# A change to a kernel

A Trainium2 kernel in raw Bass. Each change is traced through the code before it is run; then its result is given, and at the end why.

## The inputs

From the reference program:

~~~python
D_MODEL = 1024
BATCH = 1
SEQ = 512
DEPTH = 1
D_MIX = D_MODEL
C_CONV = D_MIX // 2
C_POOL = D_MIX - C_CONV
CONV_HEADS = 8
CONV_WIDTH = 31
POOL_WINDOWS = (2, 4, 8, 16)
N_POOL_GROUPS = len(POOL_WINDOWS)
POOL_GROUP = C_POOL // N_POOL_GROUPS
D_IN = 2 * C_CONV + C_POOL
D_FF = ((8 * D_MODEL // 3 + 255) // 256) * 256
RMS_EPS = 1e-6
LN_EPS = 1e-5
DEPTH_2 = 2
CHUNK = 64
Q_BLOCK = 128
N_A_LAYERS = DEPTH_2 // 2
N_B_LAYERS = DEPTH_2 - N_A_LAYERS
HEAD_DIM = 64
FOX_HEADS = D_MODEL // HEAD_DIM
DIFF_HEADS = D_MODEL // (2 * HEAD_DIM)
DIFF_V_DIM = 2 * HEAD_DIM
D_FF_2 = 2816
CONV_WIDTH_2 = 3
ROPE_THETA = 10000.0
RMS_EPS_2 = 1e-5
DN_ALPHA = (2 * DEPTH_2) ** 0.25
DN_BETA = (8 * DEPTH_2) ** -0.25
_drawn_inputs = setup_inputs
def setup_inputs(seed=0):
    out = dict(first_inputs(seed))
    for name, value in second_inputs(seed + 1).items():
        if name != "x":
            out[name + "_2"] = value
    return out
def setup_inputs(seed=0):
    import zlib
    import numpy as np
    out = dict(_drawn_inputs(seed))
    spreads = {}
    factors = {'b_in': 5.846, 'ln_b': 5.491, 'b_subln_g_2': 8.0, 'ffn_conv_b_2': 6.331}
    for name, (base, spread) in spreads.items():
        noise = np.random.default_rng([zlib.crc32(name.encode()), seed]).standard_normal(out[name].shape)
        drawn = base * np.exp(spread * noise) if base else spread * noise
        out[name] = __import__('jax').numpy.asarray(drawn.astype(out[name].dtype))
    for name, factor in factors.items():
        out[name] = (out[name] * factor).astype(out[name].dtype)
    return out
~~~

## The kernel

This version passes the check below. Parts that the changes do not touch are left out, as marked.

~~~python
from contextlib import ExitStack, contextmanager
import numpy as np
import concourse.bass as bass
from concourse import mybir
P = 128
S = 512
D = 1024
DT = D // P
QT = S // P
C_CONV = 512
CT = C_CONV // P
TAPS = 31
# ... lines 13 to 16 left out
HEAD = 64
FOX_HEADS = D // HEAD
CHUNK = 64
KEYS = S - P
# ... lines 21 to 24 left out
UNITS = DT
# ... lines 26 to 35 left out
OPEN = 1
RAW = 2
# ... lines 38 to 41 left out
STAGES = {}
_item, _turn = 0, DT
for _name, _n, _t in (("in", 12, 12), ("out", 8, 8), ("gu0", 2 * FT, 2 * FT), ("down0", 8 * len(DOWN), 8),
                      ("qkv1", 4 * UNITS, 4 * UNITS), ("out1", 8, 8), ("gu1", 2 * FT, 2 * FT),
                      ("down1", 8 * len(DOWN), 8), ("qkv2", 4 * UNITS, 4 * UNITS), ("out2", 8, 8),
                      ("gu2", 2 * FT, 2 * FT), ("down2", 8 * len(DOWN), 8)):
    STAGES[_name] = (_item, _turn)
    _item, _turn = _item + _n, _turn + _t
IN_ORDER = [("gate", 0), ("value", 0), ("pool", 0), ("pool", 1), ("gate", 1), ("value", 1),
            ("gate", 3), ("value", 3), ("gate", 2), ("value", 2), ("pool", 2), ("pool", 3)]
PE_TILE = 3
# ... lines 53 to 59 stand in the diff
CENTRED = [NORMS.index(x) for x in ("conv", "out1", "down1", "out2", "down2")]
ENDS = ["out", "down0", "out1", "down1", "out2", "down2"]
TAIL = {x: (6, 7) if x[0] == "o" else (7,) for x in ENDS}
TAIL_BASE = {x: sum(len(TAIL[y]) for y in ENDS[:i]) for i, x in enumerate(ENDS)}
SUM_BASE = {x: DT + sum(DT - len(TAIL[y]) for y in ENDS[:i]) for i, x in enumerate(ENDS)}
# ... lines 65 to 81 left out
class Nth:
    def __init__(self, base, it=0, per=0):
        if isinstance(it, int):
            base, it, per = base + it * per, 0, 0
        self.base, self.it, self.per = base, it, per
    def __add__(self, k):
        return Nth(self.base + k, self.it, self.per)
    def times(self, m, k=0):
        return Nth(self.base * m + k, self.it, self.per * m)
    def n(self, k=0):
        return self.base + k if isinstance(self.it, int) else self.it * self.per + (self.base + k)
    def slot(self, size):
        assert self.per % size == 0
        return self.base % size
    def round(self, size, k=0):
        if isinstance(self.it, int):
            return self.base // size + k
        assert self.per % size == 0
        return self.it * (self.per // size) + (self.base // size + k)
class Chain:
    def __init__(self, eng, sem):
        self.eng, self.sem, self.count, self.it, self.per = eng, sem, 0, None, 0
# ... lines 104 to 111 left out
    def link(self, ins):
        self.did(ins)
        self.sync()
    @contextmanager
    def loop(self, times, per, first=0):
# ... lines 117 to 121 left out
        self.count, self.it = start + per * (times - first), None
def two_blocks(nc, A, out):
    ctx = ExitStack()
    with ctx:
# ... lines 126 to 129 left out
        def sem(name):
            return ctx.enter_context(nc.semaphore(name))
        def sems(name, n):
            return [sem(f"{name}{i}") for i in range(n)]
        xres = sb("xres", [P, DT, S])
        XH = sb("XH", [P, DT, S], F32R)
        XL = sb("XL", [P, DT, S], F32R)
        raw = sb("raw", [P, RAW, DT, P])
# ... lines 138 to 144 left out
        work = sb("work", [P, 6, S])
# ... lines 146 to 153 left out
        first = ExitStack()
# ... lines 155 to 182 left out
        PTH = sb("PTH", [P, 2, QT * KEYS + S - P], F32R, stack=att)
        PTL = sb("PTL", [P, 2, QT * KEYS + S - P], F32R, stack=att)
# ... lines 185 to 188 left out
        wf, wf_h, wf_l = (x.rearrange("p (k h) -> p k h", h=FOX_HEADS)
                          for x in (pmap[:, 0, 0:DT * FOX_HEADS], PTH[:, 0, 0:DT * FOX_HEADS], PTL[:, 0, 0:DT * FOX_HEADS]))
        QX = sb("QX", [P, 2, 2, S], F32R, stack=fox)
        QB = sb("QB", [P, 2, 2, S], F32R, stack=fox)
        KX = sb("KX", [P, 2, S], F32R, stack=fox)
        KB = sb("KB", [P, 2, S], F32R, stack=fox)
        fox.close()
# ... lines 196 to 207 stand in the diff
        CC = work[:, 5, :].bitcast(F32R)
        gate_z, gate_e, gate_one = (pmap[0:FOX_HEADS, i, :] for i in (1, 2, 3))
        part_h = [work[:, 1 + j, :].bitcast(F32R) for j in range(2)]
        part_l = [work[:, 3 + j, :].bitcast(F32R) for j in range(2)]
# ... lines 212 to 215 left out
        bank = [pb("bank0"), pb("bank1")]
        sc = [pb("score0"), pb("score1")]
        tb = [pb("turned0"), pb("turned1")]
        ob = [pb("attended0"), pb("attended1")]
# ... lines 220 to 225 stand in the diff
        par_in = sem("par_in")
        small_in = sem("small_in")
        wf_in = sem("wf_in")
        rope_in = sem("rope_in")
        w_landed = sems("w_landed", RAW)
        first_map = sem("first_map")
        w_hi = sem("w_hi")
        w_lo = sem("w_lo")
        item_done = sem("item_done")
        bank_read = sems("bank_read", 2)
        consts = sem("consts")
        turned_x = sem("turned_x")
        turned_par = sem("turned_par")
# ... lines 239 to 269 left out
        h_lo = sems("h_lo", 2)
        g_act = sem("g_act")
        ff_lin = sems("ff_lin", 2)
        gate_done = sem("gate_done")
        gate_a, gate_b = sem("gate_a"), sem("gate_b")
        bias_ones = sem("bias_ones")
        q_packed, k_packed = sem("q_packed"), sem("k_packed")
# ... lines 277 to 282 stand in the diff
        qk_hi = sem("qk_hi")
        qk_lo = sem("qk_lo")
        s_done = sems("s_done", 2)
        mx = sems("mx", 2)
        ex = sems("ex", 2)
        pn = sems("pn", 2)
        t_done = sems("t_done", 2)
        pt_h, pt_l = sems("pt_h", 2), sems("pt_l", 2)
        o_done = sems("o_done", 2)
        o_hi = sem("o_hi")
        o_read = sems("o_read", 2)
# ... lines 294 to 297 left out
        y_copied = sems("y_copied", 2)
# ... lines 299 to 315 left out
        kv_w, b_q, b_out = cols(A["kv_w_2"]), cols(A["b_w_q_2"][0]), cols(A["b_w_out_2"][0])
        ff_in = [cols(A["ffn_w_in_2"][i]) for i in range(2)]
        downs = [cols(A["w_down"][0])] + [cols(A["ffn_w_out_2"][i]) for i in range(2)]
        def down_part(i):
            t, j = divmod(i, 4)
            sizes = LAST_DOWN if t == DT - 1 else DOWN
            return sum(sizes[:j]), sizes[j]
        def halves(kt):
# ... lines 324 to 329 stand in the diff
            return (y_copied[1], (n - 3) // 2) if n in (5, 7) else (y_copied[0], min(n, 5 if n == 6 else n) + 1)
        def at(u):
            return bass.ds(u.n(), 1)
        def weave_units(Fori, part):
            part(Nth(0), None)
            part(Nth(1), Nth(0))
            with Fori(0, (UNITS - 2) // 2) as it:
                for j in range(2):
                    part(Nth(2 + j, it, 2), Nth(1 + j, it, 2))
            part(None, Nth(UNITS - 1))
        block = ctx.enter_context(nc.Block())
        @block.sync
        def _(sp):
            def load(g, src, kt=DT):
                if not (isinstance(g.it, int) and g.base < RAW):
                    sp.wait_ge(w_lo, g.times(2).n(2 * (1 - RAW)))
                sp.dma_start(raw[:, g.slot(RAW), 0:kt, 0:src.shape[2]], src).then_inc(w_landed[g.slot(RAW)], 16)
            def stage(name, times, per, source):
                with sp.Fori(0, times) as it:
                    for j in range(per):
                        load(Nth(STAGES[name][0] + j, it, per), *source(it, j))
            xv = A["x"][0].rearrange("(q p) d -> p q d", p=P)
            for i in range(X_LOADS):
                c = slice(i * D // X_LOADS, (i + 1) * D // X_LOADS)
                sp.dma_start(xin[:, :, c], xv[:, :, c]).then_inc(x_in[i], 16)
# ... lines 355 to 358 left out
            def rows(i, r, src, signal):
                n = src.shape[0]
                sp.dma_start(prow[r:r + n, i, :], src).then_inc(signal, 16)
            load_in(0)
            load_in(1)
            for name, (r, n) in ROWS0.items():
                src = A[name]
                if len(src.shape) == 1:
                    src = src.rearrange("(t p) -> t p", p=P)
                else:
                    src = src.rearrange("l (t p) -> (l t) p", p=P)
# ... lines 370 to 379 left out
            sp.dma_start(wpool[:, :, :], A["w_pool"][0].rearrange("i g h -> g i h")).then_inc(small_in, 16)
            for n in range(4, 12):
                load_in(n)
            def tiles(w, first=0):
                def source(it, j):
                    return (w[:, :, bass.ds(it * 4 * P + (first + j) * P, P)],)
                return source
# ... lines 387 to 390 left out
            def down(name, w):
                def source(it, j):
                    k0, kt = down_part(j)
                    return (w[:, k0:k0 + kt, bass.ds(it * 2 * P + j // 4 * P, P)], kt)
                stage(name, DT // 2 - 1, 8, source)
                for i in range(4 * (DT - 2), 4 * DT):
                    k0, kt = down_part(i)
                    load(Nth(STAGES[name][0] + i), w[:, k0:k0 + kt, i // 4 * P:(i // 4 + 1) * P], kt)
# ... lines 399 to 420 stand in the diff
                    sp.wait_ge(bias_ones, 1)
                sp.wait_ge(bank_read[0], turn // 2 + 1)
                for e in range(2):
                    r = slice(HEAD * e, HEAD * e + HEAD)
                    sp.dma_start(QX[0:HEAD, u % 2, e, :].bitcast(F32), part_h[0][r, :].bitcast(F32)).then_inc(q_packed, 16)
                    sp.dma_start(QX[HEAD:P, u % 2, e, :].bitcast(F32), part_l[0][r, :].bitcast(F32)).then_inc(q_packed, 16)
                    sp.dma_start(QB[0:HEAD, u % 2, e, :].bitcast(F32), part_h[0][r, :].bitcast(F32)).then_inc(q_packed, 16)
            def pack_k(u):
                turn = STAGES["qkv1"][1] + 4 * u + 1
                if u:
                    for c in range(2):
                        sp.wait_ge(s_done[c], 4 * u)
                sp.wait_ge(bank_read[1], turn // 2 + 1)
                for e in range(2):
                    r = slice(HEAD * e, HEAD * e + HEAD)
                    sp.dma_start(KX[0:HEAD, e, :].bitcast(F32), part_l[1][r, :].bitcast(F32)).then_inc(k_packed, 16)
                    sp.dma_start(KX[HEAD:P, e, :].bitcast(F32), part_h[1][r, :].bitcast(F32)).then_inc(k_packed, 16)
                    sp.dma_start(KB[0:HEAD, e, :].bitcast(F32), part_h[1][r, :].bitcast(F32)).then_inc(k_packed, 16)
                if u:
                    pack_bias(u)
            def pack_bias(u):
                if u == 0:
                    sp.wait_ge(cc_ready, 2)
                for e in range(2):
                    for lo in range(2):
                        h = 32 * lo + 2 * u + e
                        sp.dma_start(KB[HEAD + lo:HEAD + lo + 1, e, :].bitcast(F32), CC[h:h + 1, :].bitcast(F32)).then_inc(k_packed, 16)
            def fox_load(u, j):
                g = Nth(STAGES["qkv1"][0] + 4 * u + j)
                c = j if j < 2 else 2
                src = a_in[:, :, c * D + u * P:c * D + (u + 1) * P]
# ... lines 452 to 455 left out
            for n in range(4 * UNITS + 8):
# ... lines 457 to 459 left out
                if 0 <= u < UNITS and j == 1:
# ... lines 461 to 463 left out
                if n < 4 * UNITS:
                    fox_load(*divmod(n, 4))
                else:
                    c = n - 4 * UNITS
# ... lines 468 to 475 stand in the diff
            for n in range(2 * QT):
                q, half = divmod(n, 2)
                sp.wait_ge(*y_ready(n))
                sp.dma_start(ov[:, q, half * S:(half + 1) * S], yout[:, n, :]).then_inc(y_out, 16)
            sp.wait_ge(y_out, 16 * 2 * QT)
        @block.gpsimd
        def _(pool):
            own = Chain(pool, gv)
            def low(g, kt=DT):
                s = g.slot(SLOTS)
                for half in range(2):
                    ks = halves(kt)[half]
                    pool.wait_ge(w_hi, g.times(2).n(half + 1))
                    pool.tensor_tensor(WL[:, s, ks, :], raw[:, g.slot(RAW), ks, :], WH[:, s, ks, :].bitcast(F32),
                                       ALU.subtract).then_inc(w_lo, 1)
# ... lines 491 to 493 left out
            pool.affine_select(out=identr[:, :], in_=ident[:, :], compare_op=ALU.not_equal, fill=1.0,
                               base=0, pattern=[[-1, P]], channel_multiplier=1).then_inc(consts, 1)
# ... lines 496 to 505 left out
            pool.affine_select(out=masks[:, 0, :], in_=masks[:, 0, :].bitcast(F32), compare_op=ALU.is_ge, fill=MASKED,
                               base=0, pattern=[[-1, P]], channel_multiplier=1).then_inc(consts, 1)
            pool.memset(masks[0:CHUNK, 1, CHUNK:P].bitcast(F32), MASKED).then_inc(consts, 1)
            for n, q in enumerate(slots):
                pool.memset(small[:, 64 + n:65 + n], 0.0).then_inc(q, OPEN)
            def lows_of_halves(m, follower):
                for h in range(2):
                    c = slice(h * HALF, (h + 1) * HALF)
                    for t in range(DT):
                        i = DT * h + t
                        pool.wait_ge(x_top, half_tile(m, h, t) + 1)
                        src = pairs_of[i // 2 % 3][:, i % 2, :] if m == 1 else xres[:, t, c]
# ... lines 518 to 525 left out
            def pooled(i):
# ... lines 527 to 529 left out
                src, d, side = ppad[:, i, :], 1, 0
                while d < w:
                    dst = psums[:, side, :]
                    own.link(pool.tensor_tensor(dst[:, PAD:], src[:, PAD:], src[:, PAD - d:PAD + S - d], ALU.add))
                    src, d, side = dst, 2 * d, 1 - side
# ... lines 535 to 575 left out
            def lows_of_hidden(name, layer):
                with pool.Fori(0, FT // 2) as it:
                    for j in range(2):
# ... lines 579 to 583 left out
                        pool.tensor_tensor(HL[:, bass.ds(it * 2 + j, 1), :], hid[:, j:j + 1, :],
                                           HH[:, bass.ds(it * 2 + j, 1), :].bitcast(F32), ALU.subtract).then_inc(h_lo[j], 1)
# ... lines 586 to 597 left out
            with pool.Fori(1, UNITS) as it:
                for j in range(4):
                    low(Nth(STAGES["qkv1"][0] + j + 2, it, 4), (UNIT[2:] + UNIT[:2])[j])
            lows("out1")
            lows_of_halves(3, "gu1")
            lows_of_hidden("gu1", 1)
            lows_of_down("down1")
            lows_of_halves(4, "qkv2")
            def sub_low(u):
# ... lines 607 to 612 stand in the diff
                        low(iu.times(4, STAGES["qkv2"][0] + j + 3), (UNIT[3:] + UNIT[:3])[j])
                    elif au is not None and iu is not None:
                        low(iu.times(4, STAGES["qkv2"][0] + j + 2), (UNIT[2:] + UNIT[:2])[j])
# ... lines 616 to 621 stand in the diff
            weave_units(pool.Fori, unit_lows)
            sub_low(Nth(UNITS - 1))
            lows("out2")
            lows_of_halves(5, "gu2")
            lows_of_hidden("gu2", 2)
            lows_of_down("down2", True)
        @block.tensor
        def _(pe):
# ... lines 630 to 633 left out
            def step(g, b, hi, lo, k0, k, kt, start, stop):
                if k == 0:
                    pe.wait_ge(w_lo, g.times(2).n(1))
                if k == kt - kt // 2:
                    pe.wait_ge(w_lo, g.times(2).n(2))
                s = g.slot(SLOTS)
                mm = product(banks[b][:, :], WH[:, s, k, :], WL[:, s, k, :], hi[:, k0 + k, :], lo[:, k0 + k, :],
                             start and k == 0, stop and k == kt - 1)
                if k == kt - 1:
                    mm.then_inc(item_done, 1)
# ... lines 644 to 646 left out
            def bank_free(u):
                pe.wait_ge(bank_read[u.slot(2)], u.round(2))
            def two_items(name, ready, order=tuple(range(DT))):
                g, u = STAGES[name]
                for k in order:
                    ready(k)
                    for j in range(2):
                        if k == order[0]:
                            bank_free(Nth(u + j))
                            pe.wait_ge(w_lo, 2 * (g + j + 1))
# ... lines 657 to 666 left out
            def stage(name, hi=XH, lo=XL):
                m = 1 + ENDS.index(name)
                for j in range(2, DT - 2):
                    whole(name, j, per=DT, x=(hi, lo))
                for b in range(2):
                    bank_free(Nth(STAGES[name][1] + DT - 2 + b))
                    half_item(name, DT - 2 + b, b, hi, lo, 0, DT, 0).then_inc(half_done, 1)
                half_item(name, DT - 2, 0, hi, lo, 0, DT, 1).then_inc(item_done, 1)
                half_stats(m, 0)
                half_item(name, DT - 1, 1, hi, lo, 0, DT, 1, 0, 6)
                half_widen(m, 0)
                half_item(name, DT - 1, 1, hi, lo, 0, DT, 1, 6).then_inc(item_done, 1)
# ... lines 679 to 846 left out
            def unit_steps(name, u):
                turn0 = STAGES[name][1]
                item0 = STAGES[name][0]
                for tile in range(3):
                    for k in range(DT):
                        part, kk = (tile, k) if tile < 2 else (2 + k // 4, k % 4)
                        if k == 0:
                            bank_free(u.times(4, turn0 + tile))
                        step(u.times(4, item0 + part), tile % 2, XH, XL, k - kk, kk, UNIT[part],
                             part < 3, part != 2)
                        yield
            def unit_steps_fed(name, m):
                stage_in_halves(name, m)
                if name == "qkv1":
# ... lines 861 to 880 stand in the diff
                q, k = slice(i * P, (i + 1) * P), slice(0, (i + 1) * P)
                pe.wait_ge(ex[c], used.n() + OPEN)
                pe.matmul(sc[c][:, k], QX[:, slot, e, q], KX[:, e, k], start=True, stop=False)
                pe.matmul(sc[c][:, k], QB[0:HEAD + 2, slot, e, q], KB[0:HEAD + 2, e, k], start=False, stop=False)
                pe.matmul(sc[c][:, q], identr[:, :], masks[:, 0, :], start=False, stop=True).then_inc(s_done[c], 1)
            def turn_map(b, used, src, i):
                pe.wait_ge(pn[b], used.n(1))
                pe.wait_ge(pt_l[b], used.n() + OPEN)
# ... lines 889 to 891 left out
            def attend(e, slot, turn):
                pe.wait_ge(o_read[e], turn.n() + OPEN)
# ... lines 894 to 897 left out
            def weave(steps, slot_work, counts, lead=0):
                for _ in range(lead):
                    next(steps, None)
                for sl, count in enumerate(counts):
                    slot_work(sl)
                    for _ in range(count):
                        next(steps, None)
                for _ in steps:
                    pass
            def out_steps(name, ready, ks):
                g, u = STAGES[name]
                for k in ks:
                    ready(k)
                    for j in range(2):
                        if k == 0:
# ... lines 913 to 920 stand in the diff
                    if sl == 1 and not first_unit(u):
                        turn_v("qkv1", u)
                    if sl < 8:
                        if sl == 0:
                            pe.wait_ge(q_packed, u.times(16 * 6).n(16 * 6))
                            pe.wait_ge(k_packed, u.times(16 * 10).n(16 * 10))
                        score_packed(sl, u.times(4, sl // 2), slot, sl // 2)
# ... lines 928 to 930 left out
                    if sl >= 10:
                        e = sl - 10
                        pe.wait_ge(pt_l[e], u.times(4, 4).n() + OPEN)
                        pe.wait_ge(bank_read[1], u.times(4, STAGES["qkv1"][1] + 3).round(2, 1))
                        attend(e, slot, u)
                return work_of
            def fox_part(iu, au):
                if au is None:
                    unit_steps_fed("qkv1", 2)
                elif iu is None:
                    def ready(k):
                        for e in range(2):
                            pe.wait_ge(o_read[e], k + 1 + OPEN)
# ... lines 944 to 949 left out
                    weave(unit_steps("qkv1", iu), fox_slot(au), FIRST_FOX_STEPS, DT)
                else:
                    weave(unit_steps("qkv1", iu), fox_slot(au), FOX_STEPS)
            pe.wait_ge(consts, CONSTS)
            weave_units(pe.Fori, fox_part)
            stage("out1", OH, OL)
            gate_and_up("gu1", 3)
            down("down1", 1)
            def diff_slot(u):
                slot = u.slot(2)
                first = 4 * UNITS
                def work_of(sl):
                    if sl == 1 and first_unit(u):
                        pe.wait_ge(lam_a, 1)
# ... lines 964 to 980 stand in the diff
                            pe.wait_ge(pt_l[b], u.times(2, first + 2).n() + OPEN)
                        pe.wait_ge(bank_read[1], u.times(4, STAGES["qkv2"][1] + 3).round(2, 1))
                        attend(0, slot, u + UNITS)
                return work_of
            def mean_square(u):
                pe.wait_ge(sub_sq, u.n(1))
                pe.matmul(ob[1][:, :], ones[:, :], osq[:, :], start=True, stop=True).then_inc(sub_var, 1)
            def diff_part(iu, au):
                if au is None:
                    unit_steps_fed("qkv2", 4)
                elif iu is None:
                    def ready(k):
                        pe.wait_ge(sub_lo, k + 1 + OPEN)
                    weave(out_steps("out2", ready, range(DT - 1)), diff_slot(au), (0,) * 5 + (2,) * 7)
# ... lines 995 to 1000 stand in the diff
            stage("out2", OH, OL)
            gate_and_up("gu2", 5)
            down("down2", 2)
            half_stats(6, 1)
            half_widen(6, 1)
            for n in range(2 * QT):
                q, half = divmod(n, 2)
# ... lines 1008 to 1014 left out
        def _(act):
            own = Chain(act, av)
            def high(g, kt=DT):
                s = g.slot(SLOTS)
                act.wait_ge(w_landed[g.slot(RAW)], g.round(RAW, 1) * 16)
                if not (isinstance(g.it, int) and g.base < SLOTS):
                    act.wait_ge(item_done, g.n(1 - SLOTS))
                for ks in halves(kt):
                    act.activation(WH[:, s, ks, :], raw[:, g.slot(RAW), ks, :], ACT.Copy).then_inc(w_hi, 1)
# ... lines 1024 to 1029 left out
            def norm_in_halves(m, follower=None, gain=None, tail_done=lambda: None, copies=lambda h: None):
# ... lines 1031 to 1041 left out
                def shifts(h, p):
# ... lines 1043 to 1047 left out
                    for t in (2 * p, 2 * p + 1):
                        at_t = t + (DT if m > 4 else 0)
                        act.activation(pairs_of[i % 3][:, t % 2, :], wide_mean[h][:, 0:HALF], ACT.Identity,
                                       bias=pcol(f"ln_{gain}_b_2", at_t), scale=pcol(f"ln_{gain}_g_2", at_t)).then_inc(shifted, 1)
                def pair(h, p):
# ... lines 1053 to 1057 left out
                    for t in (2 * p, 2 * p + 1):
                        i = DT * h + t
                        act.wait_ge(xn_ready, DT + half_tile(m, h, t) + 1)
                        src = pairs_of[i // 2 % 3][:, i % 2, :] if m == 1 else xres[:, t, c]
                        act.activation(XH[:, t, c], src, ACT.Copy).then_inc(x_top, 1)
# ... lines 1063 to 1078 left out
            def highs(name):
                with act.Fori(0, 2) as it:
                    for j in range(4):
                        high(Nth(STAGES[name][0] + j + 2, it, 4))
            def highs_of_down(name, last=False):
                with act.Fori(0, DT // 2 - 1) as it:
# ... lines 1085 to 1090 stand in the diff
                if t >= 2:
                    act.wait_ge(sum_tiles, t - 1)
                act.activation(tmp[t % 2], xres[:, t, :], ACT.Square).then_inc(squared, 1)
                if t in (2, 5):
                    high(Nth(t // 4))
            warm(ACT.Sqrt)
            root(0)
            for t in range(DT):
                act.wait_ge(xn_ready, t + 1)
                act.activation(XH[:, t, :], ring[t % 4], ACT.Copy).then_inc(x_hi, 1)
            act.wait_ge(par_ok, 1)
            gates = 0
            for n, (kind, c) in enumerate(IN_ORDER):
                high(Nth(n + 2))
                u = Nth(STAGES["in"][1] + n)
                if kind == "gate":
                    act.wait_ge(item_done, n + 1)
                    if gates >= 2:
                        used = [i for i, x in enumerate(IN_ORDER) if x[0] == "value"][gates - 2]
                        act.wait_ge(bank_read[1], (DT + used) // 2 + 1)
                    act.activation(sig[:, gates % 2, :], bank[0][:, :], ACT.Sigmoid, bias=pcol("b_in", CT + c)).then_inc(bank_read[0], 1)
                    gates += 1
                elif kind == "pool":
                    act.wait_ge(item_done, n + 1)
                    act.wait_ge(consts, CONSTS)
                    act.activation(ppad[:, c, PAD:], bank[u.slot(2)][:, :], ACT.Identity,
                                   bias=pcol("b_in", 2 * CT + c)).then_inc(bank_read[u.slot(2)], 1)
                if 3 <= n < 7:
                    act.wait_ge(taps_split, 2)
                    for j in range((n - 3) * DIAG_CHUNK, min((n - 2) * DIAG_CHUNK, TAPS)):
                        act.activation(dg_h[:, j, :], ident[:, :], ACT.Copy,
                                       scale=tap_h[:, j:j + 1].bitcast(F32)).then_inc(diag_h, 1)
                if n == 10:
                    act.wait_ge(bank_read[1], (DT + in_item("value", PE_TILE)) // 2 + 1)
# ... lines 1125 to 1147 left out
            def gate_hidden(it, j):
# ... lines 1149 to 1151 left out
                act.activation(act_g[:, j, :], ff_banks(it, j)[0][:, :], ACT.Silu).then_inc(bank_read[0], 1)
# ... lines 1153 to 1162 left out
            def load_gates():
                act.wait_ge(item_done, STAGES["qkv1"][0])
                act.dma_start(wf[:, :, :], a_in[:, :, 3 * D:3 * D + FOX_HEADS]).then_inc(wf_in, 16)
# ... lines 1166 to 1176 left out
            def exps(n, used):
                c, k = n % 2, (n // 2 + 1) * P
                act.wait_ge(mx[c], used.n(1))
                act.activation(pmap[:, n % 4, 0:k], sc[c][:, 0:k], ACT.Exp, bias=small[:, n % 4:n % 4 + 1],
                               accum_out=small[:, 4 + n % 4:5 + n % 4]).then_inc(ex[c], 1)
            def map_hi(b, used, head, i):
                act.wait_ge(t_done[b], used.n(1))
                act.activation(keys_of(PTH, head, i),
                               tb[b][:, 0:(i + 1) * P].rearrange("p (j q) -> p j q", q=P), ACT.Copy).then_inc(pt_h[b], 1)
            def value_hi(layer, u):
                act.wait_ge(v_turned, u.n(layer * UNITS + 1))
# ... lines 1188 to 1199 stand in the diff
                for sl in range(13):
                    if au is not None:
                        if sl == 2:
                            value_hi(0, au)
                        if sl < 8:
                            exps(sl, au.times(4, sl // 2))
                        if 2 <= sl < 10:
                            n = sl - 2
                            map_hi(n % 2, au.times(4, n // 2), n % 2, n // 2)
                        if sl >= 11:
# ... lines 1210 to 1212 left out
                            act.activation(OH[r, at(au), :], ob[e][r, :].rearrange("p (a s) -> p a s", a=1), ACT.Copy).then_inc(o_hi, 1)
                    if iu is not None and sl in SLOT_OF_ITEM:
                        j = SLOT_OF_ITEM.index(sl)
                        if j < 2:
                            act.wait_ge(item_done, iu.times(4, STAGES["qkv1"][0] + j + 1).n())
                            if au is not None:
                                act.wait_ge((q_packed, k_packed)[j], iu.times(16 * (6, 10)[j]).n())
                            act.activation(part_h[j], bank[j][:, :], ACT.Copy,
                                           scale=1.0 if j else HEAD ** -0.5).then_inc(qk_hi, 1)
# ... lines 1222 to 1233 left out
            def conv_hidden(name, layer):
                warm(ACT.Silu)
                def hidden(it, j):
                    g = Nth(STAGES[name][0] + 2 * j, it, 4)
                    for side, dst in ((0, act_g), (1, hid)):
                        act.wait_ge(item_done, g.n(1 + side))
                        if side == 0:
                            act.wait_ge(hid_ready[j], Nth(FT * (layer - 1) + j, it, 2).round(2) + OPEN)
                        else:
                            act.wait_ge(h_lo[j], Nth(FT * layer + j, it, 2).round(2) + OPEN)
                        n = it * 2 + (j + FT * side)
                        act.activation(dst[:, j, :], ff_banks(it, j)[side][:, :], ACT.Identity, bias=ff_par(layer - 1, 3, n),
                                       scale=ff_par(layer - 1, 2, n)).then_inc(ff_lin[side], 1)
                        high(g + side + 3)
                    act.wait_ge(bank_read[0], Nth(STAGES[name][1] + 2 * j, it, 4).round(2, 1))
                    act.activation(act_g[:, j, :], act_g[:, j, :], ACT.Silu).then_inc(g_act, 1)
                    act.wait_ge(hid_ready[j], Nth(FT * (layer - 1) + j, it, 2).round(2, 1) + OPEN)
                    act.activation(HH[:, bass.ds(it * 2 + j, 1), :], hid[:, j:j + 1, :], ACT.Copy).then_inc(h_hi, 1)
# ... lines 1252 to 1259 left out
            def load_rope():
                act.wait_ge(item_done, STAGES["qkv2"][0])
                act.dma_start(rope[:, :, :], A["rope"].rearrange("a p s -> p a s")).then_inc(rope_in, 16)
                act.dma_start(lamr[:, :], A["b_lambda_2"].rearrange("o a d -> o (a d)")).then_inc(rope_in, 16)
            norm_in_halves(4, "qkv2", "ffn", load_rope)
            def sub_root(u):
                act.wait_ge(sub_var, u.n(1))
                act.activation(osq[:, :], ob[1][:, :], ACT.Ln, bias=small[:, 46:47], scale=1.0 / P).then_inc(sub_ln, 1)
                act.wait_ge(sub_ln, u.n(1))
                act.activation(osq[:, :], osq[:, :], ACT.Exp, scale=-0.5).then_inc(sub_rs, 1)
# ... lines 1270 to 1272 left out
            def diff_part(iu, au):
                first = 4 * UNITS
                before = None if au is None or (isinstance(au.it, int) and au.base == 0) else au + -1
                for sl in range(13):
# ... lines 1277 to 1291 stand in the diff
                            act.activation(osb[:, :], ob[0][:, :], ACT.Copy).then_inc(o_read[0], 1)
                            if iu is not None:
                                value_out("qkv2", iu)
                            act.wait_ge(o_read[0], au.n(UNITS + 1) + OPEN)
                            act.activation(osq[:, :], osb[:, :], ACT.Square).then_inc(sub_sq, 1)
                    if iu is not None:
                        if sl in (7, 11):
                            j = (sl - 7) // 4
                            act.wait_ge(roped, iu.times(2, j + 1).n())
                            act.activation(QKH[:, iu.slot(2), j, :], qk[:, :], ACT.Copy).then_inc(qk_hi, 1)
                        if sl == 12 and au is None:
                            value_out("qkv2", iu)
                        if sl in (4, 8):
                            j = sl // 4 - 1
                            act.wait_ge(item_done, iu.times(4, STAGES["qkv2"][0] + j + 1).n())
                            for r in range(4):
                                o = r + 1 - 2 * (r % 2)
                                act.activation(rot[32 * r:32 * r + 32, :], bank[j][32 * o:32 * o + 32, :], ACT.Copy).then_inc(rot_ready, 1)
# ... lines 1310 to 1334 left out
        def _(dve):
# ... lines 1336 to 1361 left out
            def moments(n, width, eps, h=None):
# ... lines 1363 to 1365 left out
                count = stat(n, h or 0)
# ... lines 1367 to 1437 left out
            def counted(per):
                return lambda first, times: own.loop(times, per)
# ... lines 1440 to 1465 left out
            def taps(c, a, b):
                for j in range(a, b):
# ... lines 1468 to 1472 left out
                    else:
                        ins = dve.scalar_tensor_tensor(out=part, in0=upad[:, c, j:j + S], scalar=tap(j, c),
# ... lines 1475 to 1481 left out
            def add_conv(c, k):
                if k:
                    dve.wait_ge(cv_sum, k)
                add = dve.tensor_tensor(ssum, ssum, vconv[:, c, :], ALU.add)
# ... lines 1486 to 1603 left out
            def conv_hidden(name, layer):
                def hidden(it, j):
                    h = Nth(FT * (layer - 1) + j, it, 2)
                    for side, dst in ((0, act_g), (1, hid)):
                        n = it * 2 + (j + FT * side)
                        src = ff_banks(it, j)[side]
# ... lines 1610 to 1627 left out
            def make_lambda():
# ... lines 1629 to 1638 left out
                dve.tensor_scalar(lam_row[2], lam_row[2], LAMBDA_INIT, None, ALU.add).then_inc(lam_a, 1)
# ... lines 1640 to 1642 left out
            def head_scaled(u):
                dve.wait_ge(sub_rs, u.n(1))
                dve.scalar_tensor_tensor(out=osb[:, :], in0=osb[:, :], scalar=small[:, 47:48], in1=osq[:, :],
                                         op0=ALU.mult, op1=ALU.mult).then_inc(sub_n, 1)
            def diff_part(iu, au):
                first = 4 * UNITS
                for sl in range(13):
                    if au is not None:
# ... lines 1651 to 1656 left out
                        if sl in (2, 4, 6, 8):
                            i = sl // 2 - 1
                            k, m = (i + 1) * P, 2 * (i % 2)
                            for c in range(2):
                                dve.wait_ge(ex[c], au.times(4, first + i).n(1) + OPEN)
# ... lines 1662 to 1665 left out
                            dve.scalar_tensor_tensor(out=pmap[:, m, 0:k], in0=pmap[:, m, 0:k], scalar=small[:, 8 + m:9 + m],
                                                     in1=pmap[:, m + 1, 0:k], op0=ALU.mult, op1=ALU.subtract).then_inc(pn[i % 2], 1)
                        if sl in (4, 6, 8, 10):
                            i = sl // 2 - 2
                            map_lo(i % 2, au.times(2, first + i // 2), 0, i)
                    if iu is not None and sl in (5, 9):
                        j = (sl - 5) // 4
                        scale = 1.0 if j else HEAD ** -0.5
                        dve.wait_ge(rot_ready, iu.times(8, 4 * j).n(4))
# ... lines 1675 to 1687 stand in the diff
            clear_sums()
            residual("out2", 1, ALPHA, "attn")
            conv_hidden("gu2", 2)
            residual("down2", len(DOWN), ALPHA, "ffn")
            for n in (5, 7):
# ... lines 1693 to 1717 left out
~~~

## The check

Each version is built for the chip and then run in the instruction-level simulator with its race detector on. The run must end, and the outputs must be finite and agree with the reference within bounds. A version can fail by a data race, a semaphore race, a deadlock, NaN or inf, wrong values, a read of memory that it has not written, or a refusal by the build. The simulator fills memory that was never written with NaN and refuses most reads of bytes that still belong to an earlier tile. The race detector takes semaphore waits and drains, with what follows from them, as order. Queue order serves between TensorE's matmuls and transposes, except in the row-tile case below; on another engine it does not order a compute instruction's write after an earlier compute instruction's read, whatever the distance. It also counts as data races, when nothing orders them, two engines on one PSUM bank and 32-partition quadrant, reads included; two matmuls from different row tiles of one tiling mode into one bank and quadrant; and two Pool instructions in which different Q7 cores both read or both write the same 16 partitions, the cores being counted from each operand's start partition. A wait on an engine's compute instruction covers its earlier compute instructions. Most reads of SBUF or PSUM bytes last written under another tensor's name are refused, padding included.

## Change 1, to the kernel above

~~~diff
--- before.py
+++ after.py
@@ -53,7 +53,8 @@
 X_LOADS = 4
 FOX_STEPS = (2,) * 12
 FIRST_FOX_STEPS = (0, 0, 1, 1, 2, 2, 2, 2, 2, 2, 1, 1)
-DIFF_STEPS = (2, 2, 2, 2, 2, 2, 2, 2, 1, 3, 3, 1)
+DIFF_STEPS = (2, 2, 2, 2, 2, 2, 2, 3, 2, 2, 3)
+FIRST_DIFF_STEPS = (0, 0, 1, 2, 2, 2, 2, 2, 1, 1, 3)
 DIAG_CHUNK = 8
 NORMS = ["x", "conv", "out", "down0", "out1", "down1", "out2", "down2"]
 NORM = [0, 2, 3, 4, 5, 6, 7]
@@ -196,12 +197,13 @@
         dif = ExitStack()
         QKH = sb("QKH", [P, 2, 2, S], F32R, stack=dif)
         QKL = sb("QKL", [P, 2, 2, S], F32R, stack=dif)
+        QHZ, QLZ = (x[:, 1, 0:2 * S].rearrange("p (c s) -> p c s", c=2) for x in (PTH, PTL))
         rope = sb("rope", [P, 2, S], stack=dif)
         lamr = sb("lamr", [1, 4 * HEAD], stack=dif)
         dif.close()
         att.close()
         vt = work[:, 0, :]
-        rot = work[:, 1, :]
+        rot_sin = work[:, 1, :]
         qk = work[:, 2, :]
         osb = work[:, 3, :]
         osq = work[:, 4, :]
@@ -220,6 +222,7 @@
         wide_rstd, wide_mean = [sc[0], tb[0]], [sc[1], tb[1]]
         halves_of = [bank, ob]
         banks = bank + ob
+        rot = ob[1]
         y_bank = [ob[0], bank[0], bank[1], ob[1], sc[0], sc[1], ob[0], bank[0]]
         x_in = sems("x_in", X_LOADS)
         rows0_in = sem("rows0_in")
@@ -277,6 +280,8 @@
         hid_ready = sems("hid_ready", 2)
         roped = sem("roped")
         rot_ready = sem("rot_ready")
+        rope_parts = sem("rope_parts")
+        zeros_ready, q_padded = sem("zeros_ready"), sem("q_padded")
         cc_ready = sem("cc_ready")
         v_turned = sem("v_turned")
         v_hi = sem("v_hi")
@@ -324,6 +329,8 @@
             return slice(0, kt - kt // 2), slice(kt - kt // 2, kt)
         def ff_banks(it, j):
             return ob if isinstance(it, int) and j == 1 else bank
+        def first_unit(u):
+            return isinstance(u.it, int) and u.base == 0
         def keys_of(x, head, i):
             return x[:, head, i * P:i * P + (i + 1) * KEYS].rearrange("p (j s) -> p j s", s=KEYS)[:, :, 0:P]
         def y_ready(n):
@@ -399,22 +406,6 @@
             stage("out", 2, 4, tiles(w_out0))
             stage("gu0", FT // 2, 4, pairs(w_gate, w_up))
             down("down0", downs[0])
-            def units(name, wq, wk, wv):
-                with sp.Fori(0, UNITS) as it:
-                    for j in range(4):
-                        g = Nth(STAGES[name][0] + j, it, 4)
-                        if j < 2 and name == "qkv2":
-                            src = (wq, wk)[j]
-                            sp.wait_ge(w_lo, g.times(2).n(2 * (1 - RAW)))
-                            sp.dma_start(raw[:, g.slot(RAW), :, 0:HEAD],
-                                         src[:, :, bass.ds(it * HEAD, HEAD)]).then_inc(first_map, 16)
-                            sp.wait_ge(first_map, it * 32 + 16 * (j + 1))
-                            sp.dma_start(raw[:, g.slot(RAW), :, HEAD:P],
-                                         src[:, :, bass.ds(it * HEAD + D // 2, HEAD)]).then_inc(w_landed[g.slot(RAW)], 16)
-                        elif j < 2:
-                            load(g, (wq, wk)[j][:, :, bass.ds(it * P, P)])
-                        else:
-                            load(g, wv[:, 4 * (j - 2):4 * (j - 1), bass.ds(it * P, P)], 4)
             def pack_q(u):
                 turn = STAGES["qkv1"][1] + 4 * u
                 if u == 0:
@@ -468,8 +459,42 @@
                     load(Nth(STAGES["out1"][0] + c), a_out[:, :, c * P:(c + 1) * P])
             stage("gu1", FT // 2, 4, pairs(ff_in[0], ff_in[0], FT))
             down("down1", downs[1])
-            units("qkv2", b_q, kv_w[:, :, 0:D], kv_w[:, :, D:2 * D])
-            stage("out2", 2, 4, tiles(b_out))
+            def halves_in(g, lower, upper):
+                sp.wait_ge(w_lo, g.times(2).n(2 * (1 - RAW)))
+                sp.dma_start(raw[:, g.slot(RAW), :, 0:HEAD], lower).then_inc(first_map, 16)
+                sp.dma_start(raw[:, g.slot(RAW), :, HEAD:P], upper).then_inc(w_landed[g.slot(RAW)], 16)
+            def diff_load(u, j):
+                g = Nth(STAGES["qkv2"][0] + 4 * u + j)
+                if j < 2:
+                    w = (b_q, kv_w[:, :, 0:D])[j]
+                    halves_in(g, w[:, :, u * HEAD:(u + 1) * HEAD], w[:, :, D // 2 + u * HEAD:D // 2 + (u + 1) * HEAD])
+                else:
+                    load(g, kv_w[:, 4 * (j - 2):4 * (j - 1), D + u * P:D + (u + 1) * P], 4)
+            def pad_q(u):
+                if u == 0:
+                    sp.wait_ge(zeros_ready, 2)
+                else:
+                    for c in range(2):
+                        sp.wait_ge(s_done[c], 4 * (UNITS + u))
+                slot, lo_count = u % 2, 2 * u + 1
+                for z, x, ready, count in ((QHZ, QKH, qk_hi, 2 * UNITS + lo_count), (QLZ, QKL, qk_lo, lo_count + OPEN)):
+                    sp.wait_ge(ready, count)
+                    for c in range(2):
+                        r = slice(HEAD * c, HEAD * c + HEAD)
+                        sp.dma_start(z[r, c, :].bitcast(F32), x[r, slot, 0, :].bitcast(F32)).then_inc(q_padded, 16)
+            for n in range(4 * UNITS + 8):
+                u, j = divmod(n - 5, 4)
+                if 0 <= u < UNITS and j == 0:
+                    pad_q(u)
+                if n < 4 * UNITS:
+                    diff_load(*divmod(n, 4))
+                else:
+                    c = n - 4 * UNITS
+                    g, w = Nth(STAGES["out2"][0] + c), b_out[:, :, c * P:(c + 1) * P]
+                    if c < 2:
+                        halves_in(g, w[:, :, 0:HEAD], w[:, :, HEAD:P])
+                    else:
+                        load(g, w)
             stage("gu2", FT // 2, 4, pairs(ff_in[1], ff_in[1], FT))
             down("down2", downs[2])
             ov = out[0].rearrange("(q p) d -> p q d", p=P)
@@ -607,6 +632,8 @@
                 pool.wait_ge(sub_hi, u.n(1))
                 pool.tensor_tensor(OL[:, at(u), :], osb[:, :].rearrange("p (a s) -> p a s", a=1),
                                    OH[:, at(u), :].bitcast(F32), ALU.subtract).then_inc(sub_lo, 1)
+            for x in (QHZ, QLZ):
+                pool.memset(x.bitcast(F32), 0.0).then_inc(zeros_ready, 1)
             def unit_lows(iu, au):
                 for j in range(4):
                     if au is None and j < 3:
@@ -616,6 +643,8 @@
                     if j == 0 and au is not None and not (isinstance(au.it, int) and au.base == 0):
                         sub_low(au + -1)
                     if j < 2 and iu is not None:
+                        pool.wait_ge(rope_parts, iu.times(2, j).n(1))
+                        pool.tensor_tensor(qk[:, :], qk[:, :], rot_sin[:, :], ALU.add).then_inc(roped, 1)
                         pool.wait_ge(qk_hi, iu.times(2, 2 * UNITS + j).n(1))
                         pool.tensor_tensor(QKL[:, iu.slot(2), j, :], qk[:, :], QKH[:, iu.slot(2), j, :].bitcast(F32),
                                            ALU.subtract).then_inc(qk_lo, 1)
@@ -861,20 +890,20 @@
                     head_gates()
                 turn0, item0 = STAGES[name][1], STAGES[name][0]
                 for k in range(DT):
-                    step(Nth(item0 + 2 + k // 4), 3, XH, XL, k - k % 4, k % 4, 4, k < 4, k >= 4)
+                    step(Nth(item0 + 2 + k // 4), 3 if name == "qkv1" else 2, XH, XL, k - k % 4, k % 4, 4, k < 4, k >= 4)
             def turn_v(name, u):
                 pe.wait_ge(bank_read[0], u.times(4, STAGES[name][1] + 2).round(2, 1))
                 bank_free(u.times(4, STAGES[name][1] + 3))
                 for q in range(QT):
                     mm = pe.transpose(bank[1][:, q * P:(q + 1) * P], vt[:, q * P:(q + 1) * P], ident[:, :])
                 mm.then_inc(v_turned, 1)
-            def score(n, used, slot, rows, i):
+            def score(n, used, slot, i):
                 c = n % 2
                 q, k = slice(i * P, (i + 1) * P), slice(0, (i + 1) * P)
                 pe.wait_ge(ex[c], used.n() + OPEN)
-                pe.matmul(sc[c][:, k], QKH[rows, slot, 0, q], QKL[rows, slot, 1, k], start=True, stop=False)
-                pe.matmul(sc[c][:, k], QKH[rows, slot, 0, q], QKH[rows, slot, 1, k], start=False, stop=False)
-                pe.matmul(sc[c][:, k], QKL[rows, slot, 0, q], QKH[rows, slot, 1, k], start=False, stop=False)
+                pe.matmul(sc[c][:, k], QLZ[:, c, q], QKH[:, slot, 1, k], start=True, stop=False)
+                pe.matmul(sc[c][:, k], QHZ[:, c, q], QKH[:, slot, 1, k], start=False, stop=False)
+                pe.matmul(sc[c][:, k], QHZ[:, c, q], QKL[:, slot, 1, k], start=False, stop=False)
                 pe.matmul(sc[c][:, q], identr[:, :], masks[:, 1, :], start=False, stop=True).then_inc(s_done[c], 1)
             def score_packed(n, used, slot, i):
                 c, e = n % 2, n % 2
@@ -913,8 +942,6 @@
                             bank_free(Nth(u + j))
                         step(Nth(g + j), (u + j) % 2, OH, OL, 0, k, DT, True, True)
                         yield
-            def first_unit(u):
-                return isinstance(u.it, int) and u.base == 0
             def fox_slot(u):
                 slot = u.slot(2)
                 def work_of(sl):
@@ -964,17 +991,17 @@
                         pe.matmul(tb[0][:, 0:1], ones[0:1, :], lam_row[2], start=True, stop=True).then_inc(lam_b, 1)
                     if sl == 3 and first_unit(u):
                         pe.wait_ge(lam_d, 1)
-                    if sl == 1:
+                    if sl == 1 and not first_unit(u):
                         turn_v("qkv2", u)
                     if sl == 2 and not (isinstance(u.it, int) and u.base == 0):
                         mean_square(u + -1)
                     if sl < 8:
                         if sl == 0:
+                            pe.wait_ge(q_padded, u.times(64).n(64))
                             pe.wait_ge(qk_lo, u.times(2, 2).n() + OPEN)
-                        rows = slice(HEAD * (sl % 2), HEAD * (sl % 2) + HEAD)
-                        score(sl, u.times(4, first + sl // 2), slot, rows, sl // 2)
-                    if sl in (3, 5, 7, 9):
-                        i = (sl - 3) // 2
+                        score(sl, u.times(4, first + sl // 2), slot, sl // 2)
+                    if sl in (4, 6, 8, 10):
+                        i = sl // 2 - 2
                         turn_map(i % 2, u.times(2, first + i // 2), pmap[:, 2 * (i % 2), :], i)
                     if sl == 11:
                         for b in range(2):
@@ -995,6 +1022,9 @@
                     mean_square(au)
                     for _ in out_steps("out2", ready, [DT - 1]):
                         pass
+                elif first_unit(au):
+                    turn_v("qkv2", au)
+                    weave(unit_steps("qkv2", iu), diff_slot(au), FIRST_DIFF_STEPS, DT)
                 else:
                     weave(unit_steps("qkv2", iu), diff_slot(au), DIFF_STEPS)
             weave_units(pe.Fori, diff_part)
@@ -1085,6 +1115,8 @@
                     for j in range(8):
                         high(Nth(STAGES[name][0] + j + 3, it, 8), DOWN[(j + 3) % 4])
                 for i in range(4 * (DT - 2) + 3, 4 * DT + (0 if last else 2)):
+                    if name == "down1" and i >= 4 * DT:
+                        act.wait_ge(first_map, 16 * (i - 4 * DT + 1))
                     high(Nth(STAGES[name][0] + i), down_part(i)[1] if i < 4 * DT else DT)
             for t in range(DT):
                 act.wait_ge(bank_read[t % 2], t // 2 + 1)
@@ -1188,12 +1220,16 @@
                 act.activation(VH[:, u.slot(2), :], bank[1][:, :], ACT.Copy).then_inc(v_hi, 1)
             def value_out(name, iu):
                 act.wait_ge(item_done, iu.times(4, STAGES[name][0] + 4).n())
-                src = ob[1] if isinstance(iu.it, int) and iu.base == 0 else bank[0]
+                src = ob[1 if name == "qkv1" else 0] if first_unit(iu) else bank[0]
                 act.activation(vt[:, :], src[:, :], ACT.Copy).then_inc(bank_read[0], 1)
             def unit_high(name, iu, j):
+                if j >= 2 and name == "qkv2":
+                    act.wait_ge(first_map, iu.times(32, 32).n(16 * (j - 1)))
                 high(iu.times(4, STAGES[name][0] + j + 2), (UNIT[2:] + UNIT[:2])[j])
             def first_high(name, j):
                 if j < 3:
+                    if j and name == "qkv2":
+                        act.wait_ge(first_map, 32 + 16 * j)
                     high(Nth(STAGES[name][0] + j + 3), (UNIT[3:] + UNIT[:3])[j])
             SLOT_OF_ITEM = (4, 8, 10, 12)
             def fox_part(iu, au):
@@ -1277,15 +1313,15 @@
                     if au is not None:
                         if sl == 2:
                             value_hi(1, au)
+                        if sl in (4, 6, 8, 10):
+                            i = sl // 2 - 2
+                            map_hi(i % 2, au.times(2, first + i // 2), 0, i)
                         if sl < 8:
                             exps(sl, au.times(4, first + sl // 2))
                         if sl == 3 and before is not None:
                             sub_root(before)
                         if sl == 5 and before is not None:
                             sub_high(before)
-                        if sl in (3, 5, 7, 9):
-                            i = (sl - 3) // 2
-                            map_hi(i % 2, au.times(2, first + i // 2), 0, i)
                         if sl == 12:
                             act.wait_ge(o_done[0], au.n(UNITS + 1))
                             act.wait_ge(sub_lo, au.n() + OPEN)
@@ -1675,13 +1711,11 @@
                         dve.wait_ge(qk_lo, iu.times(2, j).n() + OPEN)
                         dve.scalar_tensor_tensor(out=qk[:, :], in0=bank[j][:, :], scalar=scale, in1=rope[:, 0, :],
                                                  op0=ALU.mult, op1=ALU.mult).then_inc(bank_read[j], 1)
-                        own.link(dve.scalar_tensor_tensor(out=rot[:, :], in0=rot[:, :], scalar=scale, in1=rope[:, 1, :],
-                                                          op0=ALU.mult, op1=ALU.mult))
-                        dve.wait_ge(bank_read[j], iu.times(4, STAGES["qkv2"][1] + j).round(2, 1))
-                        dve.tensor_tensor(qk[:, :], qk[:, :], rot[:, :], ALU.add).then_inc(roped, 1)
+                        dve.scalar_tensor_tensor(out=rot_sin[:, :], in0=rot[:, :], scalar=scale, in1=rope[:, 1, :],
+                                                 op0=ALU.mult, op1=ALU.mult).then_inc(rope_parts, 1)
                 if au is None:
                     make_lambda()
-            weave_units(counted(36), diff_part)
+            weave_units(counted(32), diff_part)
             head_scaled(Nth(UNITS - 1))
             dve.wait_ge(sub_n, UNITS)
             dve.wait_ge(sub_lo, UNITS + OPEN)
~~~

### Trace

1. The hunks in order.
 - DIFF_STEPS is replaced and FIRST_DIFF_STEPS added.
 - QHZ/QLZ are views of PTH/PTL row 1. `rot_sin` takes work 1, and `rot` becomes ob[1].
 - Semaphores rope_parts, zeros_ready and q_padded are new. `first_unit` moves.
 - SP: `units` is replaced by halves_in, diff_load and pad_q, using first_map, w_landed and q_padded.
 - Pool: two zero memsets, and the rope addition, which increments roped.
 - PE: the first value goes to ob[0], score reads 128 rows, turn_map moves to slots 4, 6, 8, 10, and the first unit is handled apart.
 - ACT: waits on first_map, value_out reads ob[0], and map_hi moves.
 - DVE: rope_parts replaces the link and the addition. The chain count goes from 36 to 32.

2. Views. One row of PTH holds 4*384 + 384 = 1920 elements, and QHZ takes 1024 of row 1. In the diff phase `map_hi(..., 0, i)` and `map_lo(..., 0, i)` use head 0, whose last element is below 1920, so row 0 and row 1 do not meet. The memsets cover every byte of both views. Pool issues them after lows_of_halves(4), whose last x_top wait needs the finished norm of down1, so the matmuls of down1 have completed. Bytes that pad_q never fills stay zero. Closed.

3. rot in ob[1]. In a middle trip PE's mean_square(u-1) writes ob[1], and ACT's sub_root reads it at slot 3 and waits for sub_ln. ACT writes rot at slot 4, and DVE reads it after rot_ready. Does the write at slot 8 overtake that read? At slot 7 ACT waits for roped, which Pool increments after rope_parts, which the DVE read increments. The next mean_square waits for sub_sq, from ACT's slot 12, which follows the roped wait of slot 11. The DVE operand pair is one PSUM and one SBUF tensor, which the Trainium skill's PSUM page allows (at most one tensor input from PSUM). Closed by roped and sub_sq.

4. rot_sin and qk. Pool adds after rope_parts 2u+j+1, which also covers the earlier DVE write of qk. DVE's next write waits for qk_lo 2u+j+OPEN, after Pool's subtraction. Pool's subtraction waits for qk_hi, which follows roped. Both buffers are ordered. DVE drops one link per j, so 2 per unit and 4 per loop trip: 36 - 4 = 32. That agrees.

5. pad_q. For u = 0 it waits for zeros_ready 2, qk_hi 17 and qk_lo 1+OPEN. For u = 3 it also waits for s_done 4*11 = 44, that is all scores of unit 2. Four DMAs give 64 per unit, and PE waits for 64u + 64, a full total. The next unit's DMAs follow the s_done of this one, so no later increments can fill the count. The QKH slot is rewritten after ACT's exps of unit u-2, which follow PE's q_padded wait. Closed.

6. Scores. The zeroed half of QLZ/QHZ removes the other map's 64 rows, so the 128-row product gives the same three terms: low by high, high by high, high by low. Values are kept.

7. first_map. `halves_in` for item 0 issues after w_lo 2(g-1), and for item 1 after w_lo 2g, which speaks of item g-1 and not of item g landing. Both lower DMAs can be in flight, each adding 16 to first_map, while ACT waits for `16 * (i - 4 * DT + 1)` = 16 before item 0. Can item 1's increments meet it? The removed block had `sp.wait_ge(first_map, ...)` between the halves, which kept one in flight. The Trainium skill's DMA page warns that two DMAs in flight sharing one semaphore can pass a wait early. At u = 1, pad_q(0) stands between the loads of items 4 and 5, but its waits concern qk_hi and qk_lo of unit 0, not item 4. This is a possible semaphore race, if the detector lets the two DMAs complete in either order.

8. Step tables. `weave` runs `for sl, count in enumerate(counts): slot_work(sl)`, so the slots run are exactly the length of counts. The old DIFF_STEPS has eight 2s, then 1, 3, 3, 1: twelve entries, sum 24, slots 0 to 11. The new one has seven 2s, 3, 2, 2, 3: eleven entries, sum 14+3+4+3 = 24, slots 0 to 10. FIRST_DIFF_STEPS is 0,0,1,2,2,2,2,2,1,1,3: eleven entries, sum 16, which with lead 8 is 24. The matmul steps all run. Does diff_slot still have work at slot 11? Its lines are `if sl == 11:`, the two pt_l waits, the bank_read[1] wait and `attend(0, slot, u + UNITS)`. No other printed line of the diff work calls attend. The trailing `for _ in steps` does not call slot_work.

9. The consequence for u = 0. PE runs turn_v, slots 0 to 10 with eight scores and four turn_maps, and leaves unit 0 with no attend. ACT in the same trip reaches slot 12 and waits for `o_done[0], au.n(UNITS + 1)` = 9. The fox phase gave one increment per unit to o_done[0], 8 in all. PE moves to au = 1, where its scores need ex[c] from exps that ACT issues only after slot 12 of the previous trip. PE can fill at most the free score banks and then waits on ex. The only weave of diff_slot with twelve counts is the last one, `(0,) * 5 + (2,) * 7`, reached at au = 7, far behind that wait. ACT waits on PE's attend, and PE waits on ACT's exps. Nothing else increments o_done[0].

10. Remaining places. In the first trip the value is written to banks[2] = ob[0] and value_out reads ob[0] for qkv2, so the names agree. map_hi at slot 4 precedes exps 4, and turn_map at slot 4 precedes score 4, a consistent order. Pool's addition for j = 0 needs sub_high of slot 5, before ACT's slot 7. The positions of the high calls in the diff trip are left out.

11. Weighing. The missing slot 11 stops the kernel in the first attending trip of the diff phase on every schedule. The shared first_map count stands earlier in the run but depends on how the detector orders two DMAs of one queue. The forecast is a hang: ACT at o_done[0] >= 9, with the semaphore race as the alternative.

Verdict before the run: it deadlocks (chance of passing: 3 in 100).

### Result

The version failed with a semaphore race.

~~~text
SemaphoreRace: Activation (I-9018) waits for semaphore $111 first_map >= 16, which can be met by SP (I-645) (incremented it to 16) and also by SP (I-648) (incremented it to 32): on hardware the wait may pass after either.
~~~

## Trying a fix

Step 7 found it: ACT's `first_map` >= 16 in `highs_of_down` is for item 0, but item 1's lower DMA also increments it. A repair needs one count per raw slot, at every printed wait. Steps 8 and 9's missing slot 11 is mended too, by a twelfth entry per table.

~~~diff
--- before.py
+++ after.py
@@ -54,6 +54,6 @@
 FOX_STEPS = (2,) * 12
 FIRST_FOX_STEPS = (0, 0, 1, 1, 2, 2, 2, 2, 2, 2, 1, 1)
-DIFF_STEPS = (2, 2, 2, 2, 2, 2, 2, 3, 2, 2, 3)
-FIRST_DIFF_STEPS = (0, 0, 1, 2, 2, 2, 2, 2, 1, 1, 3)
+DIFF_STEPS = (2, 2, 2, 2, 2, 2, 2, 3, 2, 2, 3, 0)
+FIRST_DIFF_STEPS = (0, 0, 1, 2, 2, 2, 2, 2, 1, 1, 3, 0)
 DIAG_CHUNK = 8
 NORMS = ["x", "conv", "out", "down0", "out1", "down1", "out2", "down2"]
@@ -232,5 +232,5 @@
         rope_in = sem("rope_in")
         w_landed = sems("w_landed", RAW)
-        first_map = sem("first_map")
+        first_map = sems("first_map", RAW)
         w_hi = sem("w_hi")
         w_lo = sem("w_lo")
@@ -462,5 +462,5 @@
             def halves_in(g, lower, upper):
                 sp.wait_ge(w_lo, g.times(2).n(2 * (1 - RAW)))
-                sp.dma_start(raw[:, g.slot(RAW), :, 0:HEAD], lower).then_inc(first_map, 16)
+                sp.dma_start(raw[:, g.slot(RAW), :, 0:HEAD], lower).then_inc(first_map[g.slot(RAW)], 16)
                 sp.dma_start(raw[:, g.slot(RAW), :, HEAD:P], upper).then_inc(w_landed[g.slot(RAW)], 16)
             def diff_load(u, j):
@@ -1117,5 +1117,5 @@
                 for i in range(4 * (DT - 2) + 3, 4 * DT + (0 if last else 2)):
                     if name == "down1" and i >= 4 * DT:
-                        act.wait_ge(first_map, 16 * (i - 4 * DT + 1))
+                        act.wait_ge(first_map[i - 4 * DT], 16)
                     high(Nth(STAGES[name][0] + i), down_part(i)[1] if i < 4 * DT else DT)
             for t in range(DT):
@@ -1225,10 +1225,10 @@
             def unit_high(name, iu, j):
                 if j >= 2 and name == "qkv2":
-                    act.wait_ge(first_map, iu.times(32, 32).n(16 * (j - 1)))
+                    act.wait_ge(first_map[j - 2], iu.times(16, 32).n())
                 high(iu.times(4, STAGES[name][0] + j + 2), (UNIT[2:] + UNIT[:2])[j])
             def first_high(name, j):
                 if j < 3:
                     if j and name == "qkv2":
-                        act.wait_ge(first_map, 32 + 16 * j)
+                        act.wait_ge(first_map[j - 1], 32)
                     high(Nth(STAGES[name][0] + j + 3), (UNIT[3:] + UNIT[:3])[j])
             SLOT_OF_ITEM = (4, 8, 10, 12)
~~~

The next lower DMA on one raw slot waits for `w_lo` of a later item than the one ACT waited for, so no uncounted increment is loose. Slots 0 and 1 match even and odd items, since `qkv2` and `out2` start at even items. The added 0 keeps both step sums at 24 and 16 and runs `attend`. The risk is in the diff phase, not run so far: the rope handoff and the left-out ACT lines that place `unit_high`. Chance of passing: 66 in 100.

The patched version passed the check.

The run confirms that the patched version passes, though it was not run on a chip. The split of `first_map` by raw slot cures the race: each ACT wait again means that its own lower half has landed, and both halves may still be in flight together. One count per raw slot is one repair, not the only one: an SP wait for item 0's full count before item 1's lower DMA would also order the two increments. The ACT lines that place `unit_high` are left out, so for their places the pass is the only evidence here. The appended 0 follows from the printed `weave`, but no run tested it alone.

## Why change 1 failed

The rule is in the Trainium skill's DMA page: two DMAs in flight that share a semaphore can fill a count with partial increments. Before the change, SP's `sp.wait_ge(first_map, it * 32 + 16 * (j + 1))` held back each upper half, so `w_landed` spoke for both. Now SP issues the upper half without that wait, and ACT's `first_map` wait is there to speak for the lower one. Item 1's increments, which that wait does not count, are ordered neither after the wait nor after item 0's increments. They can help to fill the 16, so the wait may pass before item 0's lower half has landed.

The trace in hindsight. Step 7 found the right lines, the right counts and the right rule, then left the fault as "a possible semaphore race, if the detector lets the two DMAs complete in either order". That condition was never tested, although the DMA page it cites says that completion is not FIFO per issuing engine.

Step 11 then set the hang first as certain "on every schedule", while itself noting that the first_map wait "stands earlier in the run". ACT executes `act.wait_ge(first_map, 16 * (i - 4 * DT + 1))` at the end of down1, before any diff slot, so the race is met before the missing attend.

Step 10 has one order wrong: in `diff_slot` the `if sl < 8:` block with `score` stands before `if sl in (4, 6, 8, 10):`, so score 4 precedes the turn_map of slot 4. No deadlock follows from that, since score 4 needs only the exps of slot 2, which ACT issues before its map_hi of slot 4.

The counts in steps 8 and 9 hold, but step 9 names the wrong wait on PE's side. For au = 1, score 0 needs only exps of unit 0, which ACT has already issued. The next matmul step then calls `bank_free` for the q item of unit 2, which needs the `bank_read[0]` increment of unit 1's `value_out`. ACT issues that only after its `o_done[0]` wait, so PE cannot get as far as a wait on unit 1's exps. The circle still closes, but the hang was never run, since the race ended the run first. The patched version removes it with a twelfth entry, 0, in both tables.

To carry over. When a change removes the issuing engine's wait between DMAs that increment one semaphore, look at each consumer's wait for an increment that it does not count. If that increment is ordered neither after the wait nor after the increments that the wait counts, it is a semaphore race; rank it by where that wait stands in the run against later faults.
